# A change to a kernel

A Trainium2 kernel in Tile. Each change is traced through the code before it is run; then its result is given, and at the end why.

## The inputs

From the reference program:

~~~python
D_MODEL = 1024
BATCH = 1
SEQ = 1024
DEPTH = 2
EPS = 1e-6
ROPE_THETA = 10000.0
NEG_INF = -1e30
HEAD_DIM = 64
N_Q_HEADS = 8
N_KV_HEADS = 2
GQA_GROUP = N_Q_HEADS // N_KV_HEADS
WINDOW = 128
BLOCK = 128
ATTN_WIDTH = N_Q_HEADS * HEAD_DIM
KV_WIDTH = N_KV_HEADS * HEAD_DIM
SSM_CH = 16
SSM_GROUPS = 32
SSM_STATE = 64
SSM_WIDTH = SSM_GROUPS * SSM_CH
N_MEM = 256
X_HEADS = 4
X_HEAD_DIM = 128
X_WIDTH = X_HEADS * X_HEAD_DIM
MIX_WIDTH = ATTN_WIDTH + SSM_WIDTH + X_WIDTH
SPLIT_SIZES = (ATTN_WIDTH, KV_WIDTH, KV_WIDTH, ATTN_WIDTH, SSM_WIDTH, SSM_WIDTH, X_WIDTH, X_WIDTH)
IN_WIDTH = sum(SPLIT_SIZES)
SPLIT_POINTS = tuple(int(v) for v in np.cumsum(SPLIT_SIZES)[:-1])
kernel_name = "hymba_style_swa_s5_memxattn_trunk"
~~~

The reference program's inputs, by name, type and shape:

~~~text
x: float32 [1, 1024, 1024]
mem: float32 [1, 256, 1024]
positions: int32 [1, 1024]
norm_g: float32 [2, 1024]
w_in: float32 [2, 1024, 3328]
q_norm_g: float32 [2, 64]
k_norm_g: float32 [2, 64]
sinks: float32 [2, 8]
lam_re: float32 [2, 32, 64]
lam_im: float32 [2, 32, 64]
log_dt: float32 [2, 32]
b_re: float32 [2, 32, 64, 16]
b_im: float32 [2, 32, 64, 16]
c_re: float32 [2, 32, 16, 64]
c_im: float32 [2, 32, 16, 64]
d_skip: float32 [2, 512]
w_glu: float32 [2, 512, 512]
b_glu: float32 [2, 512]
mem_norm_g: float32 [2, 1024]
w_mem_kv: float32 [2, 1024, 1024]
xq_norm_g: float32 [2, 128]
xk_norm_g: float32 [2, 128]
w_out: float32 [2, 1536, 1024]
~~~

## The kernel

This version passes the check below. Parts that the changes do not touch are left out, as marked.

~~~python
import math
from contextlib import ExitStack, nullcontext
import concourse.bass as bass
import concourse.tile as tile
from concourse import mybir
from concourse._compat import with_exitstack
from concourse.masks import make_identity
F32 = mybir.dt.float32
F32R = mybir.dt.float32r
I32 = mybir.dt.int32
AF = mybir.ActivationFunctionType
ALU = mybir.AluOpType
AX = mybir.AxisListType
P = 128
S = 1024
D = 1024
KT = D // P
DEPTH = 2
EPS = 1e-6
HD = 64
NMEM = 256
NG = 32
NST = 64
CH = 16
LC = 8
COL_AQ, COL_AK, COL_AG, COL_U, COL_SG, COL_XQ, COL_XG = 0, 512, 768, 1280, 1792, 2304, 2816
NEG = -8e30
MAGIC = 12582912.0
GC = 0.044715
GS = math.sqrt(2.0 / math.pi)
ROPE_INV = [10000.0 ** (-i / 32) for i in range(32)]
def _parts(v, bits):
    out, r = [], v
    for b in bits:
        m, e = math.frexp(r)
        h = math.ldexp(round(math.ldexp(m, b)), e - b)
        out.append(h)
        r -= h
    out.append(r)
    return out
PI2 = _parts(2.0 * math.pi, (8, 11))
LN2 = _parts(math.log(2.0), (12,))
def _slots(kind, *idx):
    return [f"{kind}{i}" for i in idx]
PLAN = {
    "hh00": _slots("H", 0), "hh01": _slots("H", 1), "hl00": _slots("H", 2), "hl01": _slots("H", 3),
    "hh10": _slots("H", 4), "hh11": _slots("H", 5), "hl10": _slots("H", 6), "hl11": _slots("H", 7),
    "xt": _slots("Z", 0, 1), "xt2": _slots("Z", 14), "xt3": _slots("Z", 15), "nh": _slots("Z", 2, 3), "gb": _slots("Z", 4),
    "raw": _slots("R", 0, 1), "wh": _slots("U", 0, 1, 2, 3), "wl": _slots("L", 0, 1, 2, 3),
    "praw": _slots("Z", 0, 1, 2, 3), "ph": _slots("U", 0, 1) + _slots("Z", 5, 6) + _slots("U", 2, 3) + _slots("Z", 11, 12),
    "pl": _slots("L", 0, 1) + _slots("Z", 7, 8) + _slots("L", 2, 3) + _slots("Z", 15) + _slots("L", 0),
# ... lines 52 to 55 left out
    "mg": _slots("G", 0, 1, 2), "xg0": _slots("Q", 0), "xg1": _slots("Q", 1), "yt": _slots("Q", 2),
    "xr": _slots("Q", 0, 1, 2),
    "pq": _slots("Z", 5), "wlt": _slots("Z", 6), "wht": _slots("Z", 7), "bb": _slots("Z", 8), "cc": _slots("Z", 9),
    "f0": _slots("Z", 10), "pw": _slots("Z", 11), "bn": _slots("Z", 12), "cm": _slots("Z", 13), "cn": _slots("Z", 14), "pm": _slots("Z", 15),
    "cs": _slots("Z", 11, 12, 18), "ef": _slots("Z", 0, 1, 16), "es": _slots("Z", 2), "tu": _slots("Z", 3, 4, 17),
    "rx": _slots("Z", 13, 14, 19), "rg": _slots("Q", 0, 1, 2), "so": _slots("Z", 15),
    "kt0": _slots("Z", 11), "kt1": _slots("Z", 12), "kt2": _slots("Z", 13), "kt3": _slots("Z", 14),
# ... lines 63 to 67 left out
    "tt": _slots("Z", 7), "qx": _slots("Z", 8), "qT": _slots("Z", 4, 17), "apr": _slots("Z", 0, 1, 9),
    "aph": _slots("Z", 2, 3, 10),
    "o000": _slots("H", 0), "o001": _slots("H", 1), "o010": _slots("H", 2), "o011": _slots("H", 3),
    "o200": _slots("H", 4), "o201": _slots("H", 5), "o100": _slots("H", 6), "o101": _slots("H", 7),
    "o210": _slots("Z", 16, 17), "o211": _slots("Z", 18, 19), "o110": _slots("Z", 9, 10), "o111": _slots("Z", 13, 14),
}
for _i in range(4):
    PLAN[f"set{_i}"] = _slots("Z", 16 + _i)
NF, NB, NL = 8, 13, 3
class Rec:
    def __init__(self, prev):
        self.prev, self.last = prev, {}
class Eng:
    def __init__(self, k, eng):
        self.k, self.eng = k, eng
    def __getattr__(self, name):
        f = getattr(self.eng, name)
        def call(*a, **kw):
            r = f(*a, **kw)
            self.k.note(r.ins, list(a) + list(kw.values()))
            return r
        return call
class Nc:
    def __init__(self, k, nc):
        self.vector, self.scalar, self.gpsimd = Eng(k, nc.vector), Eng(k, nc.scalar), Eng(k, nc.gpsimd)
        self.tensor, self.sync = Eng(k, nc.tensor), Eng(k, nc.sync)
class Trunk:
    def __init__(self, ctx, tc, a):
        self.tc, self.a = tc, a
        self.nc = Nc(self, tc.nc)
        self.hh, self.hl = [None, None], [None, None]
        self.recs, self.cur, self.ring = {}, {}, {}
        self.n = 0
        self.lastw = None
        self.sb = ctx.enter_context(tc.tile_pool(name="sb", bufs=1))
        self.ps = ctx.enter_context(tc.tile_pool(name="ps", bufs=1, space=bass.MemoryType.PSUM))
        self.dr = ctx.enter_context(tc.tile_pool(name="dr", bufs=1, space=bass.MemoryType.DRAM))
    def note(self, ins, args):
        for x in args:
            r = self.recs.get(x.tensor.name) if isinstance(x, bass.AP) else None
            if r is None:
                continue
            if r.prev is not None:
                for i in r.prev.last.values():
                    if i is not ins:
                        self.tc.add_manual_dep(
                            ins, i.name,
                            mybir.DependencyInfo(mybir.DependencyClass.NoSync, mybir.DependencyReason.DATA),
                            reason="slot order",
                        )
            r.last[ins.engine] = ins
    def t(self, tag, shape, dt=F32, bufs=1):
        self.n += 1
        if tag in PLAN:
            i = self.ring.get(tag, 0)
            self.ring[tag] = i + 1
            slot = PLAN[tag][i % len(PLAN[tag])]
            ap = self.sb.tile(shape, dt, tag=slot, name=f"{tag}_{self.n}", bufs=1)
            self.recs[ap.tensor.name] = self.cur[slot] = Rec(self.cur.get(slot))
            return ap
        return self.sb.tile(shape, dt, tag=tag, name=f"{tag}_{self.n}", bufs=bufs)
    def p(self, tag, shape, dt=F32, bufs=2):
        self.n += 1
        return self.ps.tile(shape, dt, tag=tag, name=f"{tag}_{self.n}", bufs=bufs)
    def d(self, tag, shape):
        self.n += 1
        return self.dr.tile(shape, F32, tag=f"{tag}_{self.n}", name=f"{tag}_{self.n}", bufs=1)
    def mm1(self, bank=None):
        if bank is None:
            bank = self.ring["mm"] = 1 - self.ring.get("mm", 0)
        return self.p(f"mm{bank}", [P, 512], F32, 1)
    def bg1(self):
        return self.p("bg", [P, 512], F32, 5)
    def tp1(self, dt=F32):
        return self.p("tp", [P, 512], dt, 1)
    def behind(self):
        return self.tc.issue_after(self.lastw) if self.lastw is not None else nullcontext()
    def split(self, hi, lo, src, scale=None):
        nc = self.nc
        if scale is None:
            nc.scalar.copy(hi, src)
            nc.vector.tensor_tensor(lo, src, hi.bitcast(F32), op=ALU.subtract)
        else:
            nc.scalar.activation(hi, src, AF.Copy, scale=scale)
            nc.vector.scalar_tensor_tensor(lo, src, scale, hi.bitcast(F32), op0=ALU.mult, op1=ALU.subtract)
    def sincos(self, sin_out, cos_out, ang):
        nc = self.nc
        n = ang.shape[-1]
        k, r = self.carve("set2", [n, n])
        nc.vector.tensor_scalar(k, ang, 1.0 / (2.0 * math.pi), MAGIC, op0=ALU.mult, op1=ALU.add)
        nc.vector.tensor_scalar(k, k, MAGIC, None, op0=ALU.subtract)
        src = ang
        for c in PI2:
            nc.vector.scalar_tensor_tensor(r, k, -c, src, op0=ALU.mult, op1=ALU.add)
            src = r
        nc.vector.tensor_scalar(r, r, 3.1415925, -3.1415925, op0=ALU.min, op1=ALU.max)
        nc.scalar.activation(sin_out, r, AF.Sin)
        nc.vector.scalar_tensor_tensor(k, r, -1.0, r, op0=ALU.mult, op1=ALU.max)
        nc.scalar.activation(cos_out, k, AF.Sin, bias=self.halfpi, scale=-1.0)
    def exp_exact(self, out, x):
        nc = self.nc
        w = x.shape[-1]
        xc, n, r, q, e1, e2 = self.carve("set2", [w] * 6)
        nc.vector.tensor_scalar(xc, x, -104.0, 89.0, op0=ALU.max, op1=ALU.min)
        nc.vector.tensor_scalar(n, xc, 1.0 / math.log(2.0), MAGIC, op0=ALU.mult, op1=ALU.add)
        nc.vector.tensor_scalar(n, n, MAGIC, None, op0=ALU.subtract)
        nc.vector.scalar_tensor_tensor(r, n, -LN2[0], xc, op0=ALU.mult, op1=ALU.add)
# ... lines 175 to 186 left out
    def rsqrt(self, out, ss, mul, add):
        nc = self.nc
        shp = list(ss.shape)
        v = self.t("rsv", shp, bufs=4)
        nc.vector.tensor_scalar(v, ss, mul, add, op0=ALU.mult, op1=ALU.add)
        nc.gpsimd.tensor_tensor(out, v, self.mhalf[:, 0 : shp[-1]], op=ALU.pow)
    def transposes(self, dst, srcs, ident):
        for i, s in enumerate(srcs):
            self.nc.tensor.transpose(dst[:, i * P : i * P + s.shape[0]], s, ident[0 : s.shape[0], 0 : s.shape[0]])
    def constants(self):
# ... lines 197 to 211 left out
        nc.gpsimd.iota(tki.bitcast(I32), [[1, 8], [8, 16]], base=0, channel_multiplier=0)
# ... lines 213 to 219 left out
        nc.vector.tensor_scalar(self.mask[:, P : 2 * P], tk, tq, NEG, op0=ALU.is_gt, op1=ALU.mult)
    def rope_base(self):
        nc, a = self.nc, self.a
        posi, posf, inv, ang = self.carve("set3", [8, 8, 32, 256])
        pv = a["positions"].rearrange("o (b j s) -> o s j b", b=8, s=8)
        for s in range(8):
            nc.sync.dma_start(posi.bitcast(I32)[16 * s : 16 * s + 16, :], pv[0, s])
        nc.vector.tensor_copy(posf, posi.bitcast(I32))
        for i in range(32):
            nc.gpsimd.memset(inv[:, i : i + 1], ROPE_INV[i])
        shp = [P, 8, 32]
        nc.vector.tensor_tensor(
            ang.rearrange("p (a b) -> p a b", a=8), posf.unsqueeze(2).to_broadcast(shp),
            inv.unsqueeze(1).to_broadcast(shp), op=ALU.mult,
        )
        self.cos, self.sin = self.t("rcos", shp), self.t("rsin", shp)
        f = "p a b -> p (a b)"
        self.sincos(self.sin.rearrange(f), self.cos.rearrange(f), ang)
    def rope_gain(self, g_dram, tag):
        gb = self.t(tag, [P, HD], bufs=2)
        self.nc.sync.dma_start(gb, g_dram.partition_broadcast(P))
        return gb
    def rope_tables(self, gb, b0):
        nc = self.nc
        rt = self.t("rt", [P, 2, 2, HD], bufs=2)
        shp = [P, 2, 32]
        for h in range(2):
            sl, so = slice(32 * h, 32 * h + 32), slice(32 - 32 * h, 64 - 32 * h)
            for i, (t, s) in enumerate(((self.cos, sl), (self.sin, so))):
                nc.gpsimd.tensor_tensor(
                    rt[:, i, :, sl], t[:, b0 : b0 + 2, :], gb[:, s].unsqueeze(1).to_broadcast(shp), op=ALU.mult
                )
        return rt[:, 0], rt[:, 1]
    def wload(self, src, shape, scale=None, ring="w"):
        raw = self.t("raw" if ring == "w" else ring + "raw", shape)
        for sl, ap in src:
            self.lastw = self.nc.sync.dma_start(raw[sl] if sl is not None else raw, ap).ins
        wh = self.t(ring + "h", shape, F32R)
        wl = self.t(ring + "l", shape, F32R)
        f = "p a b -> p (a b)"
        self.split(wh.rearrange(f), wl.rearrange(f), raw.rearrange(f), scale)
        return wh, wl
    def wchunk(self, w, cols, kt, scale=None, ring="w"):
        wv = w.rearrange("(k p) n -> p k n", p=P)
        res = []
        for k0 in range(0, kt, 4):
            src = []
            o = 0
            for c0, n in cols:
                src.append(((slice(None), slice(None), slice(o, o + n)), wv[:, k0 : k0 + 4, c0 : c0 + n]))
                o += n
            res.append(self.wload(src, [P, 4, 256], scale, ring))
        return res
    def wcols(self, w, cols, kt, scale=None, ring="w"):
        wv = w.rearrange("(k p) n -> p k n", p=P)
        src, o = [], 0
        for c0, n in cols:
            src.append(((slice(None), slice(None), slice(o, o + n)), wv[:, :, c0 : c0 + n]))
            o += n
        return self.wload(src, [P, kt, P], scale, ring)
    def proj_t(self, ps, wc, half, ks=range(KT), chunked=False, bs=slice(0, 4)):
        if chunked:
            mov = lambda h, k: h[half][k // 4][:, k % 4, :].rearrange("p (b s j) -> p s b j", b=4, s=8)[:, :, bs]
            ps = ps.rearrange("p (s b j) -> p s b j", b=4, s=8)[:, :, bs]
        else:
            mov = lambda h, k: h[half][k // 4][:, k % 4, :]
        wh, wl = wc
        for k in ks:
            for n, (w, h) in enumerate(((wh, self.hh), (wh, self.hl), (wl, self.hh))):
                self.nc.tensor.matmul(
                    ps, w[:, k, :], mov(h, k), start=k == 0 and n == 0, stop=k == KT - 1 and n == 2
                )
    def proj_blk(self, ps, wc, b):
        n = 0
        for k in range(KT):
            wh, wl = wc[k // 4]
            c = slice((b % 4) * P, (b % 4) * P + P)
            hv = [h[b // 4][k // 4][:, k % 4, c] for h in (self.hh, self.hl)]
            for h, w in ((hv[0], wh), (hv[0], wl), (hv[1], wh)):
                self.nc.tensor.matmul(ps, h, w[:, k % 4, :], start=n == 0, stop=n == 3 * KT - 1)
                n += 1
    def alloc_h(self, half):
        for n, h in (("hh", self.hh), ("hl", self.hl)):
            h[half] = [self.t(f"{n}{half}{q}", [P, 4, 512], F32R) for q in range(2)]
    def norm_tile(self, xt, h, gb, out):
        nc = self.nc
        ss = self.t("nss", [P, 1], bufs=4)
        nc.scalar.activation(h, xt, AF.Square, accum_out=ss)
        r = self.t("nr", [P, 1], bufs=4)
        self.rsqrt(r, ss, 1.0 / D, EPS)
        nc.vector.scalar_tensor_tensor(h, xt, r, gb, op0=ALU.mult, op1=ALU.mult)
        for q in range(2):
            pt = self.bg1()
            self.transposes(pt, [h[:, (4 * q + i) * P : (4 * q + i + 1) * P] for i in range(4)], self.ident)
            pv = pt.rearrange("p (k t) -> p k t", k=4)
            ho, lo = out(q)
            nc.scalar.copy(ho, pv)
            nc.vector.tensor_tensor(lo, pv, ho.bitcast(F32), op=ALU.subtract)
    def gvec_b(self, dram, tag):
        g = self.t(tag, [P, D])
        self.nc.sync.dma_start(g, dram.partition_broadcast(P))
        return g
    def memory_norm(self, l):
        nc, a = self.nc, self.a
        gb = self.gvec_b(a["mem_norm_g"][l], "gb")
        self.mh, self.ml = ([self.t(f"mt{i + q}", [P, 4, NMEM], F32R) for q in range(2)] for i in (0, 2))
        for m in range(2):
            xt = self.t("xt", [P, D])
            nc.sync.dma_start(xt, a["mem"][0, m * P : m * P + P, :])
            c = slice(m * P, m * P + P)
            self.norm_tile(xt, self.t("nh", [P, D]), gb, lambda q: (self.mh[q][:, :, c], self.ml[q][:, :, c]))
    def memory(self, l):
# ... lines 332 to 341 left out
        for c in range(4):
# ... lines 343 to 376 left out
            yield
    def gate(self, wc, half, tag, tscale=1.0, bank=None):
        nc = self.nc
        ps = self.mm1(bank)
        self.proj_t(ps, wc, half, range(4))
        yield
        self.proj_t(ps, wc, half, range(4, KT))
        g = self.t(tag, [P, 512])
        nc.scalar.activation(g, ps, AF.Tanh, scale=tscale)
        nc.vector.scalar_tensor_tensor(g, g, 1.0, ps, op0=ALU.add, op1=ALU.mult)
        return g
    def heads(self, k):
        return [256 * (k // 2) + HD * (k % 2) + P * i for i in range(2)]
    def columns(self, l, tiles, bank=None):
        nc, a = self.nc, self.a
        for gi, k in tiles:
# ... lines 393 to 413 left out
    def mixed(self, gi, half):
        nb = 4 if gi == 0 or half == 0 else 2
        self.o[gi, half] = [
            [self.t(f"o{gi}{half}{part}", [P, nb, 4, P], F32R) for _ in range(4 // nb)] for part in range(2)
        ]
    def mixed_block(self, gi, part, s):
        tiles = self.o[gi, s // 4][part]
        nb = 4 // len(tiles)
        return tiles[s % 4 // nb][:, s % 4 % nb]
    def mixed_store(self, gi, half, k, g):
        nc = self.nc
        hi, lo = self.o[gi, half]
        nb = 4 // len(hi)
        for i, (h, w) in enumerate(zip(hi, lo)):
            v = g[:, i * nb * P : (i + 1) * nb * P].rearrange("p (b t) -> p b t", b=nb)
            nc.scalar.copy(h[:, :, k, :], v)
            nc.gpsimd.tensor_tensor(w[:, :, k, :], v, h[:, :, k, :].bitcast(F32), op=ALU.subtract)
    def mixed_attention(self):
        nc = self.nc
        f = "p a b -> p (a b)"
        for half in range(2):
            self.mixed(0, half)
            for b in range(4):
                hi, lo = (self.mixed_block(0, part, 4 * half + b).rearrange(f) for part in range(2))
                v = self.t("mg", [P, 512])
                nc.sync.dma_start(v, self.mix[half][b].rearrange(f))
                nc.scalar.copy(hi, v)
                nc.gpsimd.tensor_tensor(lo, v, hi.bitcast(F32), op=ALU.subtract)
                yield
# ... lines 443 to 495 left out
        prev = None
# ... lines 497 to 515 left out
    def query_t(self, kv, b0, qx):
        qt = self.t("qT", [P, 8, P], F32R)
        for i in range(2):
            pt = self.tp1(F32R)
            self.transposes(pt, [qx[:, 4 * i + h].rearrange("p a d -> p (a d)") for h in range(4)], self.identr)
            self.nc.scalar.copy(qt[:, 4 * i : 4 * i + 4].rearrange("p a b -> p (a b)"), pt.bitcast(F32))
            self.qt[kv, b0 + i] = qt[:, 4 * i : 4 * i + 4]
    def attention(self, l, units):
        for kv, b in units:
            while (kv, b) not in self.qt:
                yield
            yield from self.attend(l, kv, b, self.qt.pop((kv, b)))
# ... lines 528 to 585 left out
    def sink_rows(self, l):
        self.sinks = self.t("sinks", [P, 8], bufs=2)
        self.nc.sync.dma_start(self.sinks, self.a["sinks"][l].partition_broadcast(P))
    def cross(self, i):
        for half in range(2):
            if i == 0:
                self.mixed(2, half)
            for h in range(i, 4, 2):
                yield from self.cross_unit(i, h, half)
# ... lines 595 to 649 left out
    def carve(self, tag, widths):
        t = self.t(tag, [P, 1024])
        out, o = [], 0
        for w in widths:
            out.append(t[:, o : o + w])
            o += w
        assert o <= 1024
        return out
    def ssm_shared(self):
# ... lines 659 to 698 left out
        src, cs = mag, (c1, s1)
# ... lines 700 to 712 left out
        self.poles = dict(ar=ar, ai=ai, fr=fr, fi=fi, m8=m8, c=c8, s=s8)
    def cmul(self, eng, tmp, outr, outi, ar, ai, br, bi, shape):
        n = shape[1] * (shape[2] if len(shape) > 2 else 1)
        x, y = (v[:, 0:n] for v in tmp)
        if len(shape) > 2:
            x, y = (v.rearrange("p (a b) -> p a b", a=shape[1]) for v in (x, y))
        eng.tensor_tensor(x, ar, br, op=ALU.mult)
        eng.tensor_tensor(y, ai, bi, op=ALU.mult)
        eng.tensor_tensor(outr, x, y, op=ALU.subtract)
        eng.tensor_tensor(x, ar, bi, op=ALU.mult)
        eng.tensor_tensor(y, ai, br, op=ALU.mult)
        eng.tensor_tensor(outi, x, y, op=ALU.add)
    def powers(self, eng, tmp, sqr, tr, ti, br, bi, n):
        eng.memset(tr[:, :, 0:1], 1.0)
        eng.memset(ti[:, :, 0:1], 0.0)
# ... lines 728 to 739 left out
        return br, bi
    def ssm_layer(self, l):
        nc, a = self.nc, self.a
        gs = slice(l * NG, l * NG + NG)
        v = {k: t[:, gs] for k, t in self.poles.items()}
        g = nc.gpsimd
        lo, hi = slice(0, NST), slice(NST, P)
        shp = [P, NG, CH]
        v3 = lambda t, d: t.rearrange("p (g d) -> p g d", g=NG)
        cm = self.carve("cm", [512, 512])
        bnt = self.carve("bn", [512, 512])
        for t, k in zip(bnt, ("b_re", "b_im")):
            nc.sync.dma_start(v3(t, CH)[lo], a[k][l].rearrange("g p c -> p g c"))
            nc.sync.dma_start(t[hi], t[lo])
        pw = self.carve("pw", [288, 288] + [NG] * 8)
        wlr, wli = (v3(t, 16) for t in self.carve("wlt", [512, 512]))
        whr, whi, shr, shi = (v3(t, 8) for t in self.carve("wht", [256] * 4))
        pm = self.carve("pm", [512, 512])
        br, bi = self.powers(g, pm, pw[6:10], wlr, wli, v["c"], v["s"], 16)
        self.powers(g, pm, pw[6:10], whr, whi, br, bi, 8)
        for d_, s_ in ((shr, whr), (shi, whi)):
            nc.scalar.copy(d_[lo], s_[lo])
            nc.scalar.activation(d_[hi], s_[hi], AF.Copy, scale=-1.0)
        pr, pi = v3(pw[0], 9), v3(pw[1], 9)
        self.powers(nc.vector, cm, pw[2:6], pr, pi, v["ar"], v["ai"], 9)
        p1, p2, q1, q2 = (v3(t, LC) for t in self.carve("pq", [256] * 4))
        for d_, h, s_, sign, f in (
            (p1, lo, pr, 1.0, 0), (p1, hi, pi, 1.0, 0), (p2, lo, pi, -1.0, 0), (p2, hi, pr, 1.0, 0),
            (q1, lo, pr, 1.0, 1), (q1, hi, pi, -1.0, 1), (q2, lo, pi, -1.0, 1), (q2, hi, pr, -1.0, 1),
        ):
            nc.scalar.activation(d_[h], s_[h, :, f : f + LC], AF.Copy, scale=sign)
        b1, b2 = (v3(t, CH) for t in self.carve("bb", [512, 512]))
        bb = lambda z: z.unsqueeze(2).to_broadcast(shp)
        self.cmul(nc.vector, cm, b1, b2, v3(bnt[0], CH), v3(bnt[1], CH), bb(v["fr"]), bb(v["fi"]), shp)
        cnt = self.carve("cn", [512, 512])
        cc = self.carve("cc", [512, 512])
        for t, ct, k in zip(cnt, cc, ("c_re", "c_im")):
            cn = t.rearrange("p (t a d) -> p t a d", t=4, a=2)
            src = a[k][l].rearrange("(t g) c p -> (g c) t p", t=4)
            for j in range(2):
                nc.sync.dma_start(cn[:, :, j, :], src)
            pt = self.bg1()
            self.transposes(pt, [cn[:, t4].rearrange("p a b -> p (a b)") for t4 in range(4)], self.ident)
            nc.scalar.activation(ct, pt, AF.Copy, scale=0.5)
        f0, d0, dn, dv = self.carve("f0", [512, CH, P, NG])
        g.tensor_copy(f0[lo], cc[0][lo])
        g.tensor_scalar(f0[hi], cc[1][hi], -1.0, None, op0=ALU.mult)
        nc.sync.dma_start(d0[0:NG], a["d_skip"][l].rearrange("(g c) -> g c", c=CH))
        g.tensor_copy(
            dn[0:NG].rearrange("g (c s) -> g c s", s=LC), d0[0:NG].unsqueeze(2).to_broadcast([NG, CH, LC])
        )
        pt = self.bg1()
        nc.tensor.transpose(pt[:, 0:NG], dn[0:NG], self.ident[0:NG, 0:NG])
        nc.scalar.activation(dv, pt[:, 0:NG], AF.Copy, scale=0.5)
        self.sl = dict(
            p1=p1, p2=p2, q1=q1, q2=q2, wlr=wlr, wli=wli, whr=whr, whi=whi, shr=shr, shi=shi,
            b1=b1, b2=b2, c1=v3(cc[0], CH), c2=v3(cc[1], CH), f0=v3(f0, CH), dv=dv, m8=v["m8"],
        )
    def ssm_ops(self, e):
        nc = self.nc
        sl = self.sl
        gs = slice(4 * e, 4 * e + 4)
        et, so = self.carve("es", [512, 512])
        (sp,) = self.carve("so", [512])
        eo, fo = self.carve("ef", [512, 512])
        cos, sin = self.carve("cs", [512, 512])
        to, ut = self.carve("tu", [512, 512])
        def outer(eng, so, out, p_, b_, q_, c_, op, shape):
            nb = shape[2]
            o4, x4 = (z.rearrange("p (a b c) -> p a b c", a=4, b=nb) for z in (out, so))
            up = lambda z: sl[z][:, gs].unsqueeze(3).to_broadcast(shape)
            dn = lambda z: sl[z][:, gs].unsqueeze(2).to_broadcast(shape)
            eng.tensor_tensor(o4, up(p_), dn(b_), op=ALU.mult)
            eng.tensor_tensor(x4, up(q_), dn(c_), op=ALU.mult)
            eng.tensor_tensor(o4, o4, x4, op=op)
# ... lines 815 to 836 left out
        return dict(e=eo, f=fo, t=to.rearrange("p (m g) -> p m g", g=4), u=ut, cos=cos, sin=sin)
    def swap(self, dst, src):
        self.nc.sync.dma_start(dst[0:NST], src[NST:P])
        self.nc.sync.dma_start(dst[NST:P], src[0:NST])
# ... lines 841 to 869 left out
        py = self.bg1()
# ... lines 871 to 873 left out
        nc.scalar.activation(xw, py, AF.Square, scale=2.0)
        nc.vector.scalar_tensor_tensor(xw, xw, 1.0 / GC, py, op0=ALU.add, op1=ALU.mult)
        nc.scalar.activation(xw, xw, AF.Tanh, scale=2.0 * GS * GC)
        nc.vector.scalar_tensor_tensor(gm, xw, 1.0, py, op0=ALU.add, op1=ALU.mult)
# ... lines 878 to 882 left out
        load = lambda m: wc.append(self.wcols(self.a["w_in"][l], [(COL_U + P * m, P)], KT))
# ... lines 884 to 896 left out
        for half in range(2):
# ... lines 898 to 906 left out
    def input_store(self, ps, half, m):
        nc = self.nc
        uo = self.t("gate", [P, 512])
        for s in range(LC):
            nc.scalar.copy(uo[:, (LC - 1 - s) * 64 : (LC - s) * 64], ps[:, s * 64 : s * 64 + 64])
        nc.sync.dma_start(self.us[m][:, :, half * 64 : half * 64 + 64], uo.rearrange("p (s j) -> p s j", s=LC))
        if half:
            self.fed.add(m)
    def ssm(self, eighths):
        for e in eighths:
            m, c = e // 2, slice(e % 2 * 64, e % 2 * 64 + 64)
            op = yield from self.ssm_ops(e)
            while m not in self.fed:
                yield
            yield from self.ssm_run(e, op, self.us[m][c], self.ys[m][c])
    def glu(self, l):
# ... lines 923 to 931 left out
        for half in range(2):
            yp = [[self.t(n, [P, 2, 512], F32R) for _ in range(2)] for n in ("yh", "yl")]
            yh, yl = ([z[m // 2][:, m % 2] for m in range(4)] for z in yp)
            for m in range(4):
                yt = self.t("yt", [P, 512])
                jh = slice(half * 64, half * 64 + 64)
                nc.sync.dma_start(yt.rearrange("p (s j) -> p s j", s=LC), self.ys[m][:, :, jh])
                ov = lambda z: z.rearrange("p (b s j) -> p b s j", b=4, s=LC)
                yv = yt.rearrange("p (s b j) -> p b s j", s=LC, b=4)
                nc.scalar.copy(ov(yh[m]), yv)
                nc.gpsimd.tensor_tensor(ov(yl[m]), yv, ov(yh[m]).bitcast(F32), op=ALU.subtract)
                yield
            self.mixed(1, half)
            for m in range(4):
                wh, wl = ws[m // 2]
                c = slice(m % 2 * P, m % 2 * P + P)
                ps = self.mm1(0)
                n = 0
                for k in range(4):
                    for w, y in ((wh, yh), (wh, yl), (wl, yh)):
                        nc.tensor.matmul(ps, w[:, k, c], y[k], start=n == 0, stop=n == 11)
                        n += 1
                th, g = self.carve("gt", [512, 512])
                nc.sync.dma_start(g, self.gscr[1, half, m])
                nc.scalar.activation(th, ps, AF.Tanh, bias=bg[:, m : m + 1])
                nc.vector.scalar_tensor_tensor(th, th, 1.0, g, op0=ALU.add, op1=ALU.mult)
                nc.gpsimd.tensor_tensor(g, yh[m].bitcast(F32), yl[m].bitcast(F32), op=ALU.add)
                nc.vector.tensor_tensor(g, g, th, op=ALU.mult)
                self.mixed_store(1, half, m, g)
                yield
    def rows(self, t, view, cols, load):
        if len(view.shape) == 3:
            view = view[:, :, cols]
        else:
            view = view[:, cols]
        return self.nc.sync.dma_start(*((t, view) if load else (view, t))).ins
    def project(self, l, groups, xres, xout, nxt, ring, xring, banks):
        nc = self.nc
        w = self.a["w_out"][l]
        nb = 0
        for c in range(2):
            cs = slice(512 * c, 512 * c + 512)
            wc = {}
            for gi in groups:
                for k in (0, 2):
                    if gi:
                        src = [(None, w[512 * gi + P * k : 512 * gi + P * k + 2 * P, cs].rearrange("(k p) n -> p k n", p=P))]
                    else:
                        src = [
                            (slice(HD * i, HD * i + HD), w[c : c + P, cs].rearrange("(k p) n -> p k n", p=HD))
                            for i, c in enumerate(self.heads(k))
                        ]
                    wc[gi, k] = self.wload(src, [P, 2, 512], None, ring)
            for s in range(8):
                nb += 1
                ps = self.p(banks[nb % len(banks)], [P, 512], F32, 1)
                xr = self.t(xring, [P, 512])
                with self.behind():
                    self.rows(xr, xres(s), cs, True)
                n, last = 0, 12 * len(groups) - 1
                for gi in groups:
                    hi, lo = (self.mixed_block(gi, part, s) for part in range(2))
                    for k in range(4):
                        wh, wl = (z[:, k % 2, :] for z in wc[gi, k // 2 * 2])
                        for m, ww in ((hi, wh), (hi, wl), (lo, wh)):
                            nc.tensor.matmul(ps, m[:, k, :], ww, start=n == 0, stop=n == last)
                            n += 1
                nc.vector.tensor_tensor(xr, xr, ps, op=ALU.add)
                self.rows(xr, xout(s), cs, False)
                if c and nxt is not None and s:
                    nxt(s - 1)
                yield
    def weave(self, *lanes, fill=iter(())):
        lanes = list(lanes)
        while lanes:
            for lane in list(lanes):
                if next(lane, self) is self:
                    lanes.remove(lane)
            next(fill, None)
    def run(self):
# ... lines 1012 to 1014 left out
        x1 = [self.d("x1", [P, D]) for _ in range(8)]
        res = [lambda s: xin[0, s], lambda s: x1[s]]
        dst = [lambda s: x1[s], lambda s: xo[0, s]]
        def make_norm(l):
            gb = self.gvec_b(a["norm_g"][l], "gb")
            def f(s):
                half, c = s // 4, slice((s % 4) * P, (s % 4) * P + P)
                if s % 4 == 0:
                    self.alloc_h(half)
                xt = self.t(f"xt{s}" if l == 0 and s in (2, 3) else "xt", [P, D])
                self.lastx = self.rows(xt, res[l](s), slice(0, D), True)
                self.norm_tile(
                    xt, self.t("nh", [P, D]), gb, lambda q: (self.hh[half][q][:, :, c], self.hl[half][q][:, :, c])
                )
            return f
        self.constants()
        nxt, rest = make_norm(0), ()
        for l in range(DEPTH):
            self.mix, self.gmix = ([self.d(n, [4, P, 4, P]) for _ in range(2)] for n in ("mix", "gmix"))
            self.gscr = {(gi, h, k): self.d("gscr", [P, 512]) for gi in (1, 2, 3) for h in range(2) for k in range(4)}
            self.o = {}
            self.us, self.ys = ([self.d(n, [P, LC, P]) for _ in range(4)] for n in ("uscr", "yscr"))
            self.fed, self.qt = set(), {}
            fill = self.ssm_inputs(l)
            if l == 0:
                for s in range(8):
                    nxt(s)
                    if s:
                        next(fill)
                    if s == 4:
                        self.ssm_shared()
                next(fill)
            for s in rest:
                nxt(s)
                for _ in range(8):
                    next(fill)
            with self.tc.issue_after(self.lastx):
                self.ssm_layer(l)
                if l == 0:
                    self.rope_base()
            self.weave(fill)
            self.weave(*(self.ssm(range(i, 8, 3)) for i in range(3)))
            F = [(gi, k) for gi in range(4) for k in range(4)]
            self.weave(self.columns(l, F[: NF]))
            self.weave(self.keys_values(l))
            self.sink_rows(l)
            units = [(kv, b) for kv in range(2) for b in range(8)]
            self.weave(
                *(self.attention(l, units[i::NL]) for i in range(NL)), self.queries(l),
# ... lines 1064 to 1068 left out
            self.weave(self.cross(0), self.cross(1), self.glu(l))
            xm = [self.d("xm", [P, D]) for _ in range(8)]
            mid = lambda s: xm[s]
            self.weave(self.mixed_attention())
            self.weave(self.project(l, (0,), res[l], mid, None, "f", "mg", ("mm1", "tp")))
            nxt, rest = make_norm(l + 1) if l + 1 < DEPTH else None, range(7, 8)
            self.weave(self.project(l, (2, 1), mid, dst[l], nxt, "p", "xr", ("mm0", "mm1")))
@with_exitstack
def trunk_kernel(ctx: ExitStack, tc, **a):
    Trunk(ctx, tc, a).run()
_INS = [
    "x", "mem", "positions", "norm_g", "w_in", "q_norm_g", "k_norm_g", "sinks", "lam_re", "lam_im", "log_dt",
    "b_re", "b_im", "c_re", "c_im", "d_skip", "w_glu", "b_glu", "mem_norm_g", "w_mem_kv", "xq_norm_g",
    "xk_norm_g", "w_out",
]
def build(inputs):
    import numpy as np
    import concourse.bacc as bacc
    nc = bacc.Bacc("TRN2", target_bir_lowering=False, num_devices=1)
    arrays, args = {}, {}
    for name in _INS:
        v = np.ascontiguousarray(inputs[name])
        arrays[f"in_{name}"] = v
        args[name] = nc.dram_tensor(f"in_{name}", v.shape, mybir.dt.from_np(v.dtype), kind="ExternalInput").ap()
    args["out"] = nc.dram_tensor("out_0", (1, S, D), F32, kind="ExternalOutput").ap()
    with tile.TileContext(nc, schedule_with_timeline_sim=True) as tc:
        trunk_kernel(tc, **args)
    return nc, arrays
def kernel(**inputs):
    from concourse.bass_utils import run_bass_kernel_spmd
    nc, arrays = build(inputs)
    r = run_bass_kernel_spmd(nc, [arrays], core_ids=[0])
    return r.results[0]["out_0"]
~~~

## The check

Each version is built for the chip and then run in the instruction-level simulator with its race detector on. The run must end, and the outputs must be finite and agree with the reference within bounds. A version can fail by a data race, a semaphore race, a deadlock, NaN or inf, wrong values, a read of memory that it has not written, or a refusal by the build. The simulator fills memory that was never written with NaN and refuses most reads of bytes that still belong to an earlier tile. Tile gives a tile its slot at its first write; tiles of one tag take their slots in the order in which the code first writes them, while other ready work may be reordered; a deadlock over slots is found when the kernel is built. The race detector takes semaphore waits and drains, with what follows from them, as order. Queue order serves between TensorE's matmuls and transposes, except in the row-tile case below; on another engine it does not order a compute instruction's write after an earlier compute instruction's read, whatever the distance. It also counts as data races, when nothing orders them, two engines on one PSUM bank and 32-partition quadrant, reads included; two matmuls from different row tiles of one tiling mode into one bank and quadrant; and two Pool instructions in which different Q7 cores both read or both write the same 16 partitions, the cores being counted from each operand's start partition. A wait on an engine's compute instruction covers its earlier compute instructions. Most reads of SBUF or PSUM bytes last written under another tensor's name are refused, padding included.

## Change 1, to the kernel above

~~~diff
--- before.py
+++ after.py
@@ -1,5 +1,7 @@
+import heapq
 import math
-from contextlib import ExitStack, nullcontext
+from contextlib import ExitStack
+import concourse.bacc as bacc
 import concourse.bass as bass
 import concourse.tile as tile
 from concourse import mybir
@@ -74,64 +76,246 @@
 for _i in range(4):
     PLAN[f"set{_i}"] = _slots("Z", 16 + _i)
 NF, NB, NL = 8, 13, 3
-class Rec:
-    def __init__(self, prev):
-        self.prev, self.last = prev, {}
+class Op:
+    __slots__ = ("i", "eng", "fn", "a", "kw", "acc", "pre", "post", "left", "ready", "key", "cost", "lat", "mode", "lane")
 class Eng:
-    def __init__(self, k, eng):
-        self.k, self.eng = k, eng
+    def __init__(self, tape, eng, real):
+        self.tape, self.eng, self.real = tape, eng, real
     def __getattr__(self, name):
-        f = getattr(self.eng, name)
-        def call(*a, **kw):
-            r = f(*a, **kw)
-            self.k.note(r.ins, list(a) + list(kw.values()))
-            return r
-        return call
+        fn = getattr(self.real, name)
+        return lambda *a, **kw: self.tape.add(self.eng, name, fn, a, kw)
 class Nc:
-    def __init__(self, k, nc):
-        self.vector, self.scalar, self.gpsimd = Eng(k, nc.vector), Eng(k, nc.scalar), Eng(k, nc.gpsimd)
-        self.tensor, self.sync = Eng(k, nc.tensor), Eng(k, nc.sync)
+    def __init__(self, tape, nc):
+        for n in ("vector", "scalar", "gpsimd", "tensor", "sync"):
+            setattr(self, n, Eng(tape, n, getattr(nc, n)))
+def _spots(x, rows):
+    dims = list(x.ap)
+    off = x.offset
+    p0, p1 = 0, 1
+    if rows:
+        width = dims[0][0]
+        p0, off = off // width, off % width
+        p1 = p0 + dims[0][1]
+        dims = dims[1:]
+    m = 1
+    for step, n in sorted((d for d in dims if d[0] and d[1] > 1), key=lambda d: d[0]):
+        if step * n < 2:
+            continue
+        w, k = m, 1
+        while k < n:
+            w |= w << (step * min(k, n - k))
+            k += min(k, n - k)
+        m = w
+    return m << off, p0, p1
+class Tape:
+    ENGINES = ("tensor", "vector", "scalar", "gpsimd", "sync")
+    def __init__(self):
+        self.ops, self.tiles, self.slots, self.bias, self.lane = [], {}, {}, 0.0, ""
+    def tile(self, ap, slot, make):
+        chain = self.slots.setdefault(slot, [])
+        before = self.tiles[chain[-1]]["users"] if chain else ()
+        self.tiles[ap.tensor.name] = dict(slot=slot, seen=[], before=before, prior=chain[-1] if chain else None, users=[], make=make, real=None)
+        chain.append(ap.tensor.name)
+    def add(self, eng, name, fn, a, kw):
+        op = Op()
+        op.i, op.eng, op.fn, op.a, op.kw = len(self.ops), eng, fn, a, kw
+        op.key = op.i + self.bias
+        op.lane = self.lane
+        aps = [x for x in a if isinstance(x, bass.AP)]
+        out = [kw["out"]] if "out" in kw else [aps[0]]
+        if kw.get("accum_out") is not None:
+            out.append(kw["accum_out"])
+        if name == "tensor_tensor_reduce":
+            out.append(aps[-1])
+        more = [x for k, x in kw.items() if isinstance(x, bass.AP) and k not in ("accum_out", "out")]
+        ins = (aps if "out" in kw else aps[1:]) + more
+        op.acc = [(x, True) for x in out] + [(x, False) for x in ins if not any(x is o for o in out)]
+        op.pre, op.post = set(), []
+        for x, w in op.acc:
+            t = self.tiles.get(x.tensor.name)
+            if t is None:
+                continue
+            op.pre.update(t["before"])
+            t["users"].append(op.i)
+            m, p0, p1 = _spots(x, x.space != bass.MemoryType.DRAM)
+            seen = []
+            for e in t["seen"]:
+                j, jw, jm, j0, j1 = e
+                if (w or jw) and jm & m and j0 < p1 and p0 < j1 and j != op.i:
+                    op.pre.add(j)
+                if not (w and jm & m == jm and p0 <= j0 and j1 <= p1 and j != op.i):
+                    seen.append(e)
+            seen.append((op.i, w, m, p0, p1))
+            t["seen"] = seen
+        op.cost, op.lat, op.mode = price(name, eng, out[0], ins, kw)
+        self.ops.append(op)
+        return op
+    def order(self):
+        ops = self.ops
+        for op in ops:
+            op.left, op.ready = len(op.pre), 0.0
+            for j in op.pre:
+                ops[j].post.append(op)
+        free = dict.fromkeys(self.ENGINES, 0.0)
+        mode = None
+        lanes, pipe = [0.0] * 8, 0.0
+        waiting = {e: [] for e in self.ENGINES}
+        ready = {e: [] for e in self.ENGINES}
+        for op in ops:
+            if not op.left:
+                heapq.heappush(waiting[op.eng], (0.0, op.key, op.i))
+        done, self.log = [], []
+        while len(done) < len(ops):
+            best = None
+            for e in self.ENGINES:
+                if ready[e]:
+                    t = free[e]
+                elif waiting[e]:
+                    t = max(free[e], waiting[e][0][0])
+                else:
+                    continue
+                if best is None or t < best[0]:
+                    best = (t, e)
+            t, e = best
+            while waiting[e] and waiting[e][0][0] <= t:
+                r, k, i = heapq.heappop(waiting[e])
+                heapq.heappush(ready[e], (k, i))
+            k, i = heapq.heappop(ready[e])
+            op = ops[i]
+            if e == "sync":
+                n = min(range(8), key=lanes.__getitem__)
+                t = max(t, lanes[n])
+                free[e] = t + op.cost
+                pipe = max(t + 0.9, pipe) + op.mode
+                end = pipe + op.lat
+                lanes[n] = end
+            else:
+                if e == "tensor":
+                    if mode is not None and op.mode != mode:
+                        t += MODE
+                    mode = op.mode
+                free[e] = t + op.cost
+                end = free[e] + op.lat
+            self.log.append((t, free[e], end, op))
+            done.append(op)
+            for s in op.post:
+                s.ready = max(s.ready, free[e] if s.eng == e and e != "sync" else end + HOP)
+                s.left -= 1
+                if not s.left:
+                    heapq.heappush(waiting[s.eng], (s.ready, s.key, s.i))
+        self.span = max(x[2] for x in self.log)
+        return done
+    def real(self, x):
+        t = self.tiles.get(x.tensor.name) if isinstance(x, bass.AP) else None
+        if t is None:
+            return x
+        if t["real"] is None:
+            t["real"] = t["make"]()
+        r = t["real"]
+        if x.dtype != r.dtype:
+            r = r.bitcast(x.dtype)
+        return bass.AP(tensor=r.tensor, offset=x.offset, ap=x.ap)
+    def issue(self, tc):
+        def after(ins, j):
+            tc.add_manual_dep(
+                ins, j.name, mybir.DependencyInfo(mybir.DependencyClass.NoSync, mybir.DependencyReason.DATA), reason="order"
+            )
+        last, prev = {}, {}
+        for op in self.order():
+            ins = op.fn(*map(self.real, op.a), **{k: self.real(x) for k, x in op.kw.items()}).ins
+            if op.eng in prev:
+                after(ins, prev[op.eng])
+            prev[op.eng] = ins
+            for name in {x.tensor.name for x, _ in op.acc if x.tensor.name in self.tiles}:
+                for e, j in last.get(self.tiles[name]["prior"], {}).items():
+                    if e != op.eng:
+                        after(ins, j)
+                last.setdefault(name, {})[op.eng] = ins
+HOP, MODE = 0.06, 0.2
+def price(name, eng, out, ins, kw):
+    n = 1
+    for d in list(out.ap)[1:]:
+        n *= d[1]
+    psum = any(str(x.space).endswith(bass.MemoryType.PSUM) for x in ins)
+    if eng == "tensor":
+        lhs, rhs = ins[0], ins[1]
+        wide = "full" if list(lhs.ap)[1][1] > 64 or name == "transpose" else "half"
+        if name == "transpose":
+            return (0.109 if out.dtype == F32 else 0.078), 0.18, wide
+        if lhs.dtype == F32R:
+            return max(0.112, n / 2400 + 0.0133), 0.18, wide
+        slow = 0.23 if list(lhs.ap)[-1][0] > 1 else 0.112
+        c = 2 * max(slow, 2 * n / 2400 + 0.006)
+        return (c / 2 if wide == "half" else c), 0.18, wide
+    if eng == "sync":
+        size = 1
+        for d in list(out.ap):
+            size *= d[1]
+        run = min((list(x.ap)[-1][1] if list(x.ap)[-1][0] == 1 else 1) for x in (out, ins[0])) * 4
+        rate = 280e3 if run >= 2048 else 190e3 if run >= 512 else 110e3
+        write = str(out.space).endswith(bass.MemoryType.DRAM)
+        return 0.45, 0.5 if write else 0.75, size * 4 / rate
+    if eng == "scalar":
+        c = 0.17 + 0.00083 * n if psum else 0.2 + 0.00083 * n
+        if kw.get("accum_out") is not None:
+            c += 0.2
+        return c, 0.05, None
+    if eng == "vector":
+        if name == "tensor_tensor_scan":
+            return 0.5, 0.05, None
+        if name in ("memset",):
+            return 0.07, 0.03, None
+        w = 1
+        for x in ins:
+            k = 1
+            for d in list(x.ap)[1:]:
+                k *= d[1]
+            w = max(w, k)
+        n = max(n, w)
+        if psum or name in ("tensor_scalar", "tensor_copy", "reciprocal", "tensor_reduce"):
+            c = 0.15 + 0.00104 * n
+        else:
+            c = 0.17 + 0.0013 * n
+        if name == "tensor_tensor_reduce":
+            c += 0.09
+        return c, 0.05, None
+    if name in ("memset", "iota", "affine_select", "tensor_copy"):
+        return 0.1 + 0.001 * n, 0.05, None
+    if kw.get("op") is ALU.pow:
+        return 0.45 + 0.155 * n, 0.05, None
+    return 0.3 + 0.0021 * n, 0.05, None
 class Trunk:
     def __init__(self, ctx, tc, a):
         self.tc, self.a = tc, a
-        self.nc = Nc(self, tc.nc)
+        self.tape = Tape()
+        self.nc = Nc(self.tape, tc.nc)
         self.hh, self.hl = [None, None], [None, None]
-        self.recs, self.cur, self.ring = {}, {}, {}
+        self.ring = {}
         self.n = 0
-        self.lastw = None
-        self.sb = ctx.enter_context(tc.tile_pool(name="sb", bufs=1))
-        self.ps = ctx.enter_context(tc.tile_pool(name="ps", bufs=1, space=bass.MemoryType.PSUM))
-        self.dr = ctx.enter_context(tc.tile_pool(name="dr", bufs=1, space=bass.MemoryType.DRAM))
-    def note(self, ins, args):
-        for x in args:
-            r = self.recs.get(x.tensor.name) if isinstance(x, bass.AP) else None
-            if r is None:
-                continue
-            if r.prev is not None:
-                for i in r.prev.last.values():
-                    if i is not ins:
-                        self.tc.add_manual_dep(
-                            ins, i.name,
-                            mybir.DependencyInfo(mybir.DependencyClass.NoSync, mybir.DependencyReason.DATA),
-                            reason="slot order",
-                        )
-            r.last[ins.engine] = ins
+        void = tile.TileContext(bacc.Bacc("TRN2", target_bir_lowering=False, num_devices=1))
+        void.__enter__()
+        self.void = {}
+        for n, sp in (("sb", bass.MemoryType.SB), ("ps", bass.MemoryType.PSUM), ("dr", bass.MemoryType.DRAM)):
+            pool = ctx.enter_context(tc.tile_pool(name=n, bufs=1, space=sp))
+            setattr(self, n, pool)
+            self.void[pool] = void.tile_pool(name=n, bufs=1, space=sp).__enter__()
+    def view(self, pool, slot, tag, shape, dt):
+        self.n += 1
+        name = f"{tag}_{self.n}"
+        ap = self.void[pool].tile(shape, dt, tag=name, name=name, bufs=1)
+        self.tape.tile(ap, slot, lambda: pool.tile(shape, dt, tag=slot, name=name, bufs=1))
+        return ap
     def t(self, tag, shape, dt=F32, bufs=1):
-        self.n += 1
-        if tag in PLAN:
-            i = self.ring.get(tag, 0)
-            self.ring[tag] = i + 1
-            slot = PLAN[tag][i % len(PLAN[tag])]
-            ap = self.sb.tile(shape, dt, tag=slot, name=f"{tag}_{self.n}", bufs=1)
-            self.recs[ap.tensor.name] = self.cur[slot] = Rec(self.cur.get(slot))
-            return ap
-        return self.sb.tile(shape, dt, tag=tag, name=f"{tag}_{self.n}", bufs=bufs)
+        i = self.ring.get(tag, 0)
+        self.ring[tag] = i + 1
+        slot = PLAN[tag][i % len(PLAN[tag])] if tag in PLAN else f"{tag}{i % bufs}"
+        return self.view(self.sb, slot, tag, shape, dt)
     def p(self, tag, shape, dt=F32, bufs=2):
-        self.n += 1
-        return self.ps.tile(shape, dt, tag=tag, name=f"{tag}_{self.n}", bufs=bufs)
+        i = self.ring.get(tag, 0)
+        self.ring[tag] = i + 1
+        return self.view(self.ps, f"{tag}_{i % bufs}", tag, shape, dt)
     def d(self, tag, shape):
-        self.n += 1
-        return self.dr.tile(shape, F32, tag=f"{tag}_{self.n}", name=f"{tag}_{self.n}", bufs=1)
+        return self.view(self.dr, f"{tag}_{self.n + 1}", tag, shape, F32)
     def mm1(self, bank=None):
         if bank is None:
             bank = self.ring["mm"] = 1 - self.ring.get("mm", 0)
@@ -140,8 +324,6 @@
         return self.p("bg", [P, 512], F32, 5)
     def tp1(self, dt=F32):
         return self.p("tp", [P, 512], dt, 1)
-    def behind(self):
-        return self.tc.issue_after(self.lastw) if self.lastw is not None else nullcontext()
     def split(self, hi, lo, src, scale=None):
         nc = self.nc
         if scale is None:
@@ -253,7 +435,7 @@
     def wload(self, src, shape, scale=None, ring="w"):
         raw = self.t("raw" if ring == "w" else ring + "raw", shape)
         for sl, ap in src:
-            self.lastw = self.nc.sync.dma_start(raw[sl] if sl is not None else raw, ap).ins
+            self.nc.sync.dma_start(raw[sl] if sl is not None else raw, ap)
         wh = self.t(ring + "h", shape, F32R)
         wl = self.t(ring + "l", shape, F32R)
         f = "p a b -> p (a b)"
@@ -964,7 +1146,7 @@
             view = view[:, :, cols]
         else:
             view = view[:, cols]
-        return self.nc.sync.dma_start(*((t, view) if load else (view, t))).ins
+        self.nc.sync.dma_start(*((t, view) if load else (view, t)))
     def project(self, l, groups, xres, xout, nxt, ring, xring, banks):
         nc = self.nc
         w = self.a["w_out"][l]
@@ -986,8 +1168,7 @@
                 nb += 1
                 ps = self.p(banks[nb % len(banks)], [P, 512], F32, 1)
                 xr = self.t(xring, [P, 512])
-                with self.behind():
-                    self.rows(xr, xres(s), cs, True)
+                self.rows(xr, xres(s), cs, True)
                 n, last = 0, 12 * len(groups) - 1
                 for gi in groups:
                     hi, lo = (self.mixed_block(gi, part, s) for part in range(2))
@@ -1022,7 +1203,7 @@
                 if s % 4 == 0:
                     self.alloc_h(half)
                 xt = self.t(f"xt{s}" if l == 0 and s in (2, 3) else "xt", [P, D])
-                self.lastx = self.rows(xt, res[l](s), slice(0, D), True)
+                self.rows(xt, res[l](s), slice(0, D), True)
                 self.norm_tile(
                     xt, self.t("nh", [P, D]), gb, lambda q: (self.hh[half][q][:, :, c], self.hl[half][q][:, :, c])
                 )
@@ -1048,10 +1229,9 @@
                 nxt(s)
                 for _ in range(8):
                     next(fill)
-            with self.tc.issue_after(self.lastx):
-                self.ssm_layer(l)
-                if l == 0:
-                    self.rope_base()
+            self.ssm_layer(l)
+            if l == 0:
+                self.rope_base()
             self.weave(fill)
             self.weave(*(self.ssm(range(i, 8, 3)) for i in range(3)))
             F = [(gi, k) for gi in range(4) for k in range(4)]
@@ -1075,7 +1255,10 @@
             self.weave(self.project(l, (2, 1), mid, dst[l], nxt, "p", "xr", ("mm0", "mm1")))
 @with_exitstack
 def trunk_kernel(ctx: ExitStack, tc, **a):
-    Trunk(ctx, tc, a).run()
+    k = Trunk(ctx, tc, a)
+    k.run()
+    k.tape.issue(tc)
+    return k
 _INS = [
     "x", "mem", "positions", "norm_g", "w_in", "q_norm_g", "k_norm_g", "sinks", "lam_re", "lam_im", "log_dt",
     "b_re", "b_im", "c_re", "c_im", "d_skip", "w_glu", "b_glu", "mem_norm_g", "w_mem_kv", "xq_norm_g",
~~~

### Trace

1. Hunks in order.
- Imports: `heapq` and `bacc` added, `nullcontext` dropped.
- `Rec` and the old `Eng`/`Nc` become `Op`, a recording `Eng`, `_spots`, `Tape` and `price`. Instructions are recorded, reordered and then issued.
- `Trunk.__init__`: a second, `void`, TileContext holds stand-in tiles. Real pools are `sb`, `ps`, `dr`.
- `t`, `p`, `d`: each tile goes to one named slot with `bufs=1`. PSUM tags become `mm0_0`, `mm1_0`, `bg_0..4`, `tp_0`.
- `behind`, `lastw`, `lastx` and `issue_after` go.
- `trunk_kernel` calls `k.run()` and then `k.tape.issue(tc)`.

2. Are all true dependencies in `op.pre`? `add` takes `out` or the first AP as written, plus `accum_out` and, for `tensor_tensor_reduce`, the last AP; other APs are read. For `activation(h, xt, AF.Square, accum_out=ss)` the writes are `h` and `ss`, and the read is `xt`. For `tensor_tensor(xr, xr, ps)` the filter `any(x is o for o in out)` drops the second `xr`, but the write entry conflicts with every earlier access, so nothing is lost. For `bias=self.halfpi`, `more` takes it as a read.

3. Are the element masks right? Take `dims=[[1024,128],[512,2],[1,512]]`, `off=0`. Sorted by step, step 1 with n=512 doubles up to 512 bits; step 512 with n=2 adds the second half. For n=3: k=1 shifts by 1, k=2 shifts by min(2,1)=1, giving bits 0 to 2. Zero steps are skipped, which is right for broadcasts. A negative step would be skipped too; no printed line makes one, since `input_store` writes its reversed order with eight separate slices. Partitions come from `off // width` and the count of dim 0. All dtypes are 4 bytes, so `bitcast` does not move offsets. For DRAM tiles `rows` is false and the flat mask covers the whole pattern.

4. Can the pruning of `seen` lose an edge? An entry goes only if the new write contains it in elements and partitions. Such an entry overlaps, so line `op.pre.add(j)` has already ordered it, and later accesses order against the new write. Transitivity keeps the rest.

5. Slot reuse. `before` is the prior tile's live `users` list. On each access to the new tile, `op.pre.update(t["before"])` adds all prior users recorded so far. Example `nh` on Z2, Z3: tile 2 returns to Z2; its first op depends on tile 0's Square, normalise and transposes. In `issue`, `make()` runs at the first issued op, so the real tile of that slot is created after all recorded users of its prior. The failing case would be a prior user recorded after the successor's first access: the successor is then issued early, waits for release, and the older use sits behind it in the same-engine chain.

6. Does that case arise? For PLAN tags the chain is the same as in the old code (`self.cur[slot]`). For `mm0`, `mm1` and `tp` there was one buffer already. For `bufs>1` tags rotation is now strict: `bg` cycles through five, `nss`, `nr`, `rsv` through four, `rt` and `sinks` through two. `norm_tile` uses a `bg` tile within one iteration without a yield; `ssm_layer` likewise. `rsv` is dead after its pow. In `ssm_run` the life of `py` runs from `py = self.bg1()` to the `gm` line, and the lines between are partly left out; with three lanes, five other `bg` tiles would have to be opened inside that life. The printed lines do not show it. Left open, as a possible deadlock.

7. Tag collisions. The new SBUF names are `f"{tag}{i % bufs}"`. Printed non-PLAN tags such as `rsv`, `nss`, `nr`, `rt`, `rcos`, `rsin`, `sinks` yield `rsv0`, `rt1`, `rcos0`; PLAN slots are one capital letter with a number. No clash. The `ring` keys for PSUM (`mm0`, `mm1`, `bg`, `tp`) differ from `"mm"`, which `mm1()` toggles. Space: `bufs` slots of one tag become that many single slots of the same size, so no growth. `d` uses a unique slot; `self.n + 1` matches the name that `view` gives.

8. Accumulation in PSUM. Within one output region every matmul is a write, so each depends on the last: the `start` matmul stays first. `project` uses a whole bank of 512 columns: 12 or 24 matmuls chained. `proj_blk` also chains. But does the tape order two groups in one bank with disjoint columns? The test is `jm & m`, elementwise, so it does not. The Trainium skill's PSUM page says that `first_mm` clears the bits of the whole 2 KiB bank over the written quadrants, so a second group's `start` between two matmuls of a first makes the first overwrite. `proj_t` with `chunked` and a partial `bs` can create such groups: blocks 0 and 1, then 2 and 3.

9. When would the interleaving occur? The PE picks the lowest key among ready ops. Group A was recorded before B, so B's start goes first only if A's next matmul is waiting while B's operand is ready. A's next needs `wl` or the `hl` of its blocks; B needs `hh` of later blocks. In layer 0 a fill step is recorded after `nxt(s)`, and only the norms of blocks after `s` have larger keys than it on every engine. B's `hh` needs that later block's Square, pow, normalise, transposes and copy, well after A's `hl`, whose subtraction has the lower key on VectorE. `wl` is one split of a weight; when it is loaded relative to its use lies in the left-out `ssm_inputs`. So the hazard exists in the model but the printed lines show no trip in which it must happen. `attend`, `ssm_run` and `memory` are left out in part; no guess. `qt[:, 4 * i : 4 * i + 4]` holds 512 columns per unit, the width of a whole bank. The transposes packed into `pt` do not accumulate, and order among them is free.

10. Does the issued order deadlock? `order()` pops only ops whose `left` is 0, so `done` is a topological order. `after(ins, prev[op.eng])` and the edges to the prior tile's last users point backwards in that order only. The Tile context then traces instructions in it and sees each dependency afresh, so semaphores follow from the real trace. Same-bank accesses of two engines are serialised there as well. No cycle, except under step 6.

11. `real()`: `r.bitcast(x.dtype)` if dtypes differ, then `bass.AP(tensor=r.tensor, offset=x.offset, ap=x.ap)`. The void tile has the same shape and dtype as the real one, so row width and offsets carry over. For `tki.bitcast(I32)` the lookup needs `x.tensor.name` to survive a bitcast; the old `note` used the same lookup, though there a miss was harmless. DRAM inputs are not in `tiles` and pass through.

12. Removed `issue_after` blocks and `.ins` returns: uses were `behind`, `self.lastw`, `self.lastx`. All printed users are gone; `rows` returns nothing and no caller takes it. They ordered queues only, not data.

13. `price` operands: `ins[0]` for sync and tensor exists in every printed call; `memset` and `iota` have empty `ins` but reach branches that do not index it. `list(lhs.ap)[1][1]` needs two dims, and SBUF operands have them. `make()` of pools is done while `ctx` still holds them, since `issue` runs inside `trunk_kernel`.

14. Pool accesses: `f0[hi]` reads `cc[1][hi]` with cores counted from partition 64, and full-height reads follow in `ssm_ops`, partly left out. The tape could change what lies between, but no printed line shows the waits removed.

15. Weighing: nothing certain was found. Two open possibilities remain: interleaved groups in one bank giving wrong values (step 8), and strict `bg` rotation giving a deadlock (step 6). The riskiest new access is the reuse of a slot under the new order, closed by `op.pre.update(t["before"])` with `done` being topological. Forecast: it passes, with wrong values the nearest failure.

Verdict before the run: it passes the check (chance of passing: 60 in 100).

### Result

The version deadlocked.

~~~text
DeadlockException: Deadlock detected!
Tile es_185_1082 (needed by I-1083, InstTensorTensor from kernel.py::225) is waiting for a slot of tag 'Z2' of pool 'sb' (bufs=1); all of that tag's slots are held by es_180_1022.
If the tiles on a line above must be live at the same time, raise bufs= for their tag or give some of them another tag.
  line 1282, in kernel: nc, arrays = build(inputs)
  line 1277, in build: with tile.TileContext(nc, schedule_with_timeline_sim=True) as tc:
~~~

## Trying a fix

Step 5 described this fault: a prior user recorded after the successor's first access. Here Z2 is PLAN's only slot for `es`; es_180 and es_185 lie five tile numbers apart, exactly the five `carve` calls of one `ssm_ops`. The next lane likely entered during the first's use.

~~~diff
--- before.py
+++ after.py
@@ -136,5 +136,4 @@
             if t is None:
                 continue
-            op.pre.update(t["before"])
             t["users"].append(op.i)
             m, p0, p1 = _spots(x, x.space != bass.MemoryType.DRAM)
@@ -153,4 +152,7 @@
     def order(self):
         ops = self.ops
+        for t in self.tiles.values():
+            for i in t["users"]:
+                ops[i].pre.update(t["before"])
         for op in ops:
             op.left, op.ready = len(op.pre), 0.0
~~~

`order` now sees every user of the prior tile, including those recorded later, so es_185 opens only after es_180 is finished. No space is added. The added edges may point forward in the record; a cycle would leave `best` as None. The PLAN chains match those of the passing kernel, but the strict rotation of `bg` does not. Matmul groups sharing a bank and unordered Pool reads remain possible hidden faults. Chance of passing: 57 in 100.

The patched version stopped with an error in the simulator.

~~~text
RuntimeError: I-1447: start=True matmul into bg_209_1440 clears the has_written bits of its PSUM bank on partitions 0-127 while an accumulation group is still open there (no stop=True yet): that group's next start=False matmul would overwrite its partial sums instead of accumulating
~~~

### A second try, on top of the first

The first fault is gone: `order` completed, the build no longer stops at Z2, and the simulator reached matmuls, where a fault hidden before shows. It is the one of step 8: I-1447 starts a group in bg_209_1440 while another is open. The start clears bits on partitions 0-127 over the whole bank, but `add` makes an edge only where `jm & m` overlaps. Two groups of one tile in disjoint columns therefore have no order, and the heap takes whichever matmul is ready first, even before the open group's stop. Likely the tile is `py` of the partly left-out `ssm_run`. A repair can keep the recorded order of TensorE writes within a PSUM tile. The place is `add`, since it then serves every bank: `bg`, `tp`, `mm0`, `mm1`, and the partial `bs` groups of `proj_t` too.

~~~diff
--- before.py
+++ after.py
@@ -136,4 +136,6 @@
             if t is None:
                 continue
+            if w and eng == "tensor":
+                op.pre.update(j for j in t["users"] if self.ops[j].eng == "tensor")
             t["users"].append(op.i)
             m, p0, p1 = _spots(x, x.space != bass.MemoryType.DRAM)
~~~

Each TensorE write now follows all earlier recorded ones to its tile, so a start cannot come between another group's start and stop unless the record itself interleaves them, and the kernel before the change passed with that record. Successor tiles already wait for all users. No space is added, and the edges point backwards; with the forward slot edges a cycle is possible but unlikely. Pool instructions sharing 16 partitions under the new order, as in step 14, remain the main risk. Chance of passing: 60 in 100.

The patched version passed the check.

The second run had only the first edit and no longer met the deadlock; the last run confirms both edits together on the check. The second edit was not tested without the first, and the patched version was not run on a chip. The patch cures both faults and keeps the tape. It chains all TensorE writes within a PSUM tile, so packed transposes, which step 9 left free, lose their freedom of order. That `py` is the tile, and that a lane entered during the first's use, were guesses at left-out lines, marked as likely.

## Why change 1 failed

Every user of a slot's old tile must precede the new tile's first write; the code and the first message give this rule. Before the change, Tile itself scheduled the instructions and could run a later-recorded user of the old tile while the new tile waited. The tape pins each engine's order through `after(ins, prev[op.eng])`, so a user missing from `op.pre` can end up behind the instruction that waits for it. `before` is a live list, but `add` copied what it held at that moment.

The second run showed a second fault, with its own rule. By the Trainium skill's page "PSUM — Partial Sum Buffer", a matmul with `first_mm` clears the bits of the whole 2 KiB bank on the quadrants it writes. Two groups there must not interleave if the second starts with that flag, even in disjoint columns. Elementwise masks cannot express that; edges between TensorE writes to one tile can.

On a chip. The build stops while the instructions are being ordered, so no program exists and nothing reaches a chip.

The trace in hindsight. Step 5 had the mechanism. Step 6 then closed it for planned tags with "For PLAN tags the chain is the same as in the old code" and left only `bg` open. The same chain was not the same protection, because the tape orders by its own snapshot and then pins each engine's order. The printed `"es": _slots("Z", 2)`, the `carve` in `ssm_ops`, a generator run by `yield from`, and `range(i, 8, 3)` for three lanes show a one-slot tag shared by interleaved lanes. That should have been followed.

Step 10's "No cycle, except under step 6" did not hold: a topological order over incomplete edges proves nothing about slots. Step 15 repeated the error with "closed by `op.pre.update(t["before"])` with `done` being topological".

Step 8 named the other fault, two groups in one bank ordered only elementwise, and the second run showed it. Step 9 set it aside because the printed lines showed no trip in which it must happen. A reordering heap with no edge against it was reason enough to count it as a likely failure.

To carry over. When a change records instructions and reorders them itself, check that the slot-reuse edges are taken after all users are recorded, and try it on a single-slot tag that interleaved generators share. Check too that, within one PSUM bank and quadrant, no group's `start` matmul can come between the matmuls of another group, even where their columns are disjoint.
